# A change to a kernel

A Trainium2 kernel in raw Bass. Each change is traced through the code before it is run; then its result is given, and at the end why.

## The inputs

From the reference program:

~~~python
D_MODEL = 1024
BATCH = 1
SEQ = 1024
DEPTH = 1
N_MIXERS = 2
N_LAYERS_A = (DEPTH + N_MIXERS - 1) // N_MIXERS
N_LAYERS_B = DEPTH // N_MIXERS
N_META = 16
D_RNN = D_MODEL
N_LRU_BLOCKS = 4
LRU_BLOCK = D_RNN // N_LRU_BLOCKS
CONV_WIDTH = 4
LRU_C = 8.0
HEAD_DIM = 64
N_Q_HEADS = D_MODEL // HEAD_DIM
N_KV_HEADS = 4
Q_PER_KV = N_Q_HEADS // N_KV_HEADS
WINDOW = 128
QKV_WIDTH = (N_Q_HEADS + 2 * N_KV_HEADS) * HEAD_DIM
N_BUCKETS = 32
MAX_EXACT = N_BUCKETS // 2
MAX_DISTANCE = WINDOW
N_EXPERTS = 64
TOP_K = 8
N_GROUPS = 8
TOPK_GROUPS = 4
D_EXPERT = 256
D_SHARED = 256
ROUTED_SCALE = 2.5
EXPERT_BLOCK = 256
ALPHA = (2 * DEPTH) ** 0.25
BETA = (8 * DEPTH) ** -0.25
LN_EPS = 1e-5
kernel_name = "hybrid_rglru_swa_sink_moe_deepnorm"
_drawn_inputs = setup_inputs
def setup_inputs(seed: int = 0) -> dict:
    key = jax.random.key(seed)
    ks = jax.random.split(key, 24)
    f32 = jnp.float32
    nrm = lambda k, s, sc: jax.random.normal(k, s, f32) * sc
    u = jax.random.uniform(ks[8], (N_LAYERS_A, D_RNN), f32, minval=0.9, maxval=0.999)
    s8 = u ** (1.0 / LRU_C)
    a_param = jnp.log(s8) - jnp.log1p(-s8)
    return {
        "x": nrm(ks[0], (BATCH, SEQ, D_MODEL), 1.0),
        "meta_tokens": nrm(ks[1], (N_META, D_MODEL), 1.0),
        "rg_w_in": nrm(ks[2], (N_LAYERS_A, D_MODEL, 2 * D_RNN), D_MODEL ** -0.5),
        "rg_b_in": nrm(ks[3], (N_LAYERS_A, 2 * D_RNN), 0.01),
        "rg_conv_w": nrm(ks[4], (N_LAYERS_A, CONV_WIDTH, D_RNN), CONV_WIDTH ** -0.5),
        "rg_conv_b": nrm(ks[5], (N_LAYERS_A, D_RNN), 0.01),
        "rg_w_gates": nrm(ks[6], (N_LAYERS_A, N_LRU_BLOCKS, LRU_BLOCK, 2 * LRU_BLOCK), LRU_BLOCK ** -0.5),
        "rg_b_gates": nrm(ks[7], (N_LAYERS_A, N_LRU_BLOCKS, 2 * LRU_BLOCK), 0.01),
        "rg_a_param": a_param,
        "rg_w_out": nrm(ks[9], (N_LAYERS_A, D_RNN, D_MODEL), D_RNN ** -0.5 * BETA),
        "attn_w_qkv": nrm(ks[10], (N_LAYERS_B, D_MODEL, QKV_WIDTH), D_MODEL ** -0.5),
        "attn_sinks": nrm(ks[11], (N_LAYERS_B, N_Q_HEADS), 1.0),
        "attn_w_o": nrm(ks[12], (N_LAYERS_B, N_Q_HEADS * HEAD_DIM, D_MODEL), (N_Q_HEADS * HEAD_DIM) ** -0.5 * BETA),
        "rel_bias_table": nrm(ks[13], (N_BUCKETS, N_Q_HEADS), 0.5),
        "ln_gain": 1.0 + nrm(ks[14], (DEPTH, 2, D_MODEL), 0.02),
        "ln_bias": nrm(ks[15], (DEPTH, 2, D_MODEL), 0.02),
        "router_w": nrm(ks[16], (DEPTH, D_MODEL, N_EXPERTS), D_MODEL ** -0.5),
        "router_bias": nrm(ks[17], (DEPTH, N_EXPERTS), 0.01),
        "expert_w_gu": nrm(ks[18], (DEPTH, N_EXPERTS, D_MODEL, 2 * D_EXPERT), D_MODEL ** -0.5),
        "expert_w_down": nrm(ks[19], (DEPTH, N_EXPERTS, D_EXPERT, D_MODEL), D_EXPERT ** -0.5 * BETA),
        "shared_w_gu": nrm(ks[20], (DEPTH, D_MODEL, 2 * D_SHARED), D_MODEL ** -0.5),
        "shared_w_down": nrm(ks[21], (DEPTH, D_SHARED, D_MODEL), D_SHARED ** -0.5 * BETA),
    }
def setup_inputs(seed=0):
    import zlib
    import numpy as np
    out = dict(_drawn_inputs(seed))
    spreads = {}
    factors = {'rg_b_gates': 16.76}
    for name, (base, spread) in spreads.items():
        noise = np.random.default_rng([zlib.crc32(name.encode()), seed]).standard_normal(out[name].shape)
        drawn = base * np.exp(spread * noise) if base else spread * noise
        out[name] = __import__('jax').numpy.asarray(drawn.astype(out[name].dtype))
    for name, factor in factors.items():
        out[name] = (out[name] * factor).astype(out[name].dtype)
    return out
~~~

## The kernel

This version passes the check below. Parts that the changes do not touch are left out, as marked.

~~~python
import concourse.bass as bass
import numpy as np
from concourse import mybir
from concourse.alu_op_type import AluOpType as ALU
ACT = mybir.ActivationFunctionType
AX = mybir.AxisListType.X
F32 = mybir.dt.float32
F32R = mybir.dt.float32r
BF16 = mybir.dt.bfloat16
I32 = mybir.dt.int32
U32 = mybir.dt.uint32
P = 128
D = 1024
KT = D // P
N_META = 16
SEQ = 1024
L = N_META + SEQ
CHUNK = 348
LP = 3 * CHUNK
TILES = -(-L // P)
ROWS = [min(P, L - i * P) for i in range(TILES)]
LRU_BLOCKS = 4
LB = D // LRU_BLOCKS
LT = LB // P
CONV = 4
LRU_C = 8.0
EARLY = KT - LT
AHEAD = 2
E = 64
TOP_K = 8
GROUPS = 8
GSIZE = E // GROUPS
TOP_GROUPS = 4
F = 256
FT = F // P
ROUTED_SCALE = 2.5
ALPHA = 2.0 ** 0.25
LN_EPS = 1e-5
BIG = 3e38
SQ = 32
NQ = P // SQ
QD = D // NQ
REST = (36, 0)
BLOCK = tuple(P + r for r in REST)
GB = tuple(-(-n // SQ) for n in BLOCK)
LO = 64
assert max(REST) <= LO
# ... lines 48 to 54 stand in the diff
assert GB[0] + (MORE_MAX - 1) * NQ <= SLOTS
HALF = E // 2
# ... lines 57 to 63 left out
DOWNS = tuple(4 if r else 2 for r in REST)
# ... lines 65 to 67 left out
C_BIN, C_CW, C_CB, C_BG, C_AP = 0, 16, 48, 56, 72
# ... lines 69 to 73 left out
    def at(self, name, offset, shape, dtype):
        return self.nc.alloc_sbuf_tensor_at(name, list(shape), dtype, offset=self.base + offset)
class Chain:
    def __init__(self, eng, sem):
        self.eng, self.sem, self.n = eng, sem, 0
    def step(self, ins):
        self.n += 1
        ins.then_inc(self.sem, 1)
        self.eng.wait_ge(self.sem, self.n)
# ... lines 83 to 86 left out
def build(nc, hT, h_rows, w_in, chan, w_gates, w_out, ln, router_w, router_b, w_gu, w_down,
          sh_gu, sh_down, out):
    m = SbufMap(nc)
    sem = lambda name: nc.alloc_semaphore(name)
    bank = nc.alloc_psum_tensor("bank", [P, 8, 512], F32)
    h1_rows = nc.dram_tensor("h1_rows", (L, D), F32).ap()
    h1_quarters = h1_rows.rearrange("t (q f) -> (t q) f", q=NQ)
    expert_list = nc.dram_tensor("expert_list", (LIST, 2), F32).ap()
    routed_rows = nc.dram_tensor("routed_rows", (ALL_ROWS, D), F32).ap()
    sched_dram = nc.dram_tensor("sched_dram", (P, 4), I32).ap()
# ... lines 97 to 101 left out
    iota_e = m.at("iota_e", o + 1280, [P, E], F32)
# ... lines 103 to 105 left out
    rank_f = m.at("rank_f", o + 1824, [P, 2, TOP_K], F32)
    pick = m.at("pick", o + 1600, [P, 2, 6], F32)
    block_id = m.at("block_id", o + 2112, [P, 1], F32)
    block_id_i = m.at("block_id_i", o + 2144, [P, 1], I32)
# ... lines 110 to 116 stand in the diff
    par = m.at("par", o + 5056, [P, C_N], F32)
    lru_coef = m.at("lru_coef", o + 5376, [P, 2, KT], F32)
    sp_tmp = m.at("sp_tmp", o + 5440, [P, 4, KT], F32)
    stats = m.at("stats", o + 5568, [P, 2, 6], F32)
    mv = m.at("mv", o + 5632, [P, 2], F32)
    rstd = m.at("rstd", o + 5664, [P, 2], F32)
    mask = m.at("mask", o + 5696, [P, E], BF16)
# ... lines 124 to 128 left out
    from_row = [m.at(f"from_row{j}", o + 5312 + 32 * j, [P, 6], I32) for j in range(2)]
# ... lines 130 to 156 left out
    h_in = m.at("h_in", 83200, [P, D], F32)
    hot = m.at("hot", 87296, [P, TOP_K, E], F32)
    picked = m.at("picked", 89344, [P, TOP_K, E], F32)
    ln_b = m.at("ln_b", 91392, [P, 2, D], F32)
    rw = m.at("rw", 209600, [P, KT, E], F32)
    scores = m.at("scores", o + 1024, [P, E], F32)
    choice = m.at("choice", 66432, [P, E], F32)
    top_of = m.at("top_of", 66176, [P, GROUPS, 8], F32)
    small = m.at("small", 211648, [P, 10, 8], F32)
    idx_u = m.at("idx_u", 211968, [P, 2, 8], U32)
    ghot = m.at("ghot", 212032, [P, TOP_GROUPS, GROUPS], F32)
    expert = m.at("expert", 212160, [P, TOP_K], F32)
    h1T = m.at("h1T", 132992, [P, KT, LP], F32)
    h1 = m.at("h1", 166432, [P, TILES, D], F32)
# ... lines 171 to 178 left out
    lists = m.at("lists", 66816, [P, LINE, 2], F32)
# ... lines 180 to 189 left out
    sched_i = m.at("sched_i", 127776, [P, 6], I32)
    ranked = m.at("ranked", 127808, [P, 5, E], F32)
    ranked_i = m.at("ranked_i", 127808, [P, 5, E], I32)
# ... lines 193 to 222 left out
    z_hi_ready, z_lo_ready = sem("z_hi_ready"), sem("z_lo_ready")
    dve_steps, pool_n = [], [0]
    cols = lambda i: slice(i * P, i * P + ROWS[i])
# ... lines 226 to 248 left out
    with nc.Block() as block:
# ... lines 250 to 289 left out
        def _(pool):
# ... lines 291 to 307 left out
            s.step(pool.iota(block_id_i[:, :], pattern=[[1, 1]], base=0, channel_multiplier=1))
# ... lines 309 to 314 stand in the diff
            pool.memset(blank[:, :], 0.0).then_inc(blank_ready, 1)
# ... lines 316 to 461 left out
        def _(dve):
            s = Chain(dve, dve_step)
            dve.wait_ge(pool_step, 1)
            for k in range(KT):
                dve.wait_ge(hT_hi_ready, k + 1)
                dve.tensor_tensor(hT_lo[:, k, :], hT_raw[:, k, :], hT_hi[:, k, :].bitcast(F32),
                                  ALU.subtract).then_inc(hT_lo_ready, 1)
            dve.wait_ge(places_ready, 1)
            dve.tensor_scalar(lane_i[:, :], block_id_i[:, :], 2, 3, ALU.logical_shift_right,
# ... lines 471 to 482 stand in the diff
            v = sp_tmp[:, 3, :]
# ... lines 484 to 539 left out
            dve_steps.append(s.n)
# ... lines 541 to 548 stand in the diff
    h1_stored = sem("h1_stored")
    place_ready, listed = sem("place_ready"), sem("listed")
    pool_steps = pool_n[0]
    sh_loaded = sem("sh_loaded")
# ... lines 553 to 558 stand in the diff
    from_ready, of_step, of_ready = sem("from_ready"), sem("of_step"), sem("of_ready")
# ... lines 560 to 567 left out
    def loads(i, j):
# ... lines 569 to 575 stand in the diff
    y_rest_ready = sem("y_rest_ready")
    sp_pass, pool_pass, pe_pass = sem("sp_pass"), sem("pool_pass"), sem("pe_pass")
    dve_pass = sem("dve_pass")
    def blocks_to_run(eng):
# ... lines 580 to 585 stand in the diff
            for b in range(2):
# ... lines 587 to 589 left out
    with nc.Block() as block:
        @block.sync
        def _(sp):
            for i, r in enumerate(ROWS):
                if i == TILES - 1:
                    sp.wait_ge(z_lo_ready, AHEAD + TILES)
# ... lines 596 to 600 left out
                if i == 0:
                    sp.dma_start(ln_b[:, :, :], ln[0:2, :].unsqueeze(0).to_broadcast([P, 2, D])
                                 ).then_inc(b_loaded, 16)
                    sp.dma_start(rw[:, :, :], router_w.rearrange("(k p) e -> p k e", p=P)
                                 ).then_inc(b_loaded, 16)
                    sp.dma_start(rbias[:, :], router_b.to_broadcast([P, E])).then_inc(b_loaded, 16)
                if i >= 1:
                    sp.wait_ge(norm_ready, i)
                    sp.dma_start(h1_rows[cols(i - 1), :], h1[0:ROWS[i - 1], i - 1, :]
                                 ).then_inc(h1_stored, 16)
# ... lines 611 to 623 stand in the diff
                             w_gu[bass.ds(e, 1), :, f].rearrange("o p k c -> p (o k) c")
                             ).then_inc(wgu_loaded[j % 2][f], 16)
            def load_wd(i, j):
                e = of_block(sp, i + j, 1, E - 1)
# ... lines 628 to 642 stand in the diff
                         ).then_inc(sdn_loaded, 16)
            sp.dma_start(ln_f[:, :, :], ln[2:4, :].unsqueeze(0).to_broadcast([P, 2, D])
                         ).then_inc(lnf_loaded, 16)
# ... lines 646 to 651 stand in the diff
# ... lines 652 to 658 left out
        def _(pool):
            s = Chain(pool, pool_step)
            s.n = pool_steps
            pool.memset(h1T[:, :, L:LP], 0.0).then_inc(z_clear, 1)
            pool.wait_ge(list_cleared, 16)
            def enlist(i):
                r = ROWS[i]
                pool.wait_ge(place_ready, i + 1)
                for j in range(TOP_K):
                    pool.indirect_dma_start(
# ... lines 669 to 690 stand in the diff
# ... lines 691 to 693 left out
                for g in range(GB[b]):
                    pool.indirect_dma_start(
# ... lines 696 to 702 stand in the diff
            fetch(0, 0)
            fetch(0, 1)
# ... lines 705 to 710 stand in the diff
# ... lines 711 to 719 left out
                for half, r in enumerate((P, REST[b])[0:STORES[b]]):
                    pool.indirect_dma_start(
# ... lines 722 to 724 left out
                        in_=ysb[b][0:r, half, :], in_offset=None, compute_op=ALU.add
# ... lines 726 to 741 stand in the diff
                if i == 0:
                    pe.wait_ge(consts_ready, 1)
                if i:
                    pe.wait_ge(h1T_moved, i)
                for k in range(KT):
                    mm = pe.transpose(bank[:, 4 + k // 4, (k % 4) * P:(k % 4) * P + r],
                                      h1[0:r, i, k * P:(k + 1) * P], ident[0:r, 0:r])
                mm.then_inc(turned, 1)
            def logits(i):
                r = ROWS[i]
                pe.wait_ge(h1T_moved, i + 1)
                if i == 0:
                    pe.wait_ge(b_loaded, 48)
                if i >= 2:
                    pe.wait_ge(rank_read, i - 1)
                for k in range(KT):
                    mm = pe.matmul(bank[0:r, 6 + i % 2, 0:E], h1T[:, k, cols(i)], rw[:, k, :],
                                   start=(k == 0), stop=(k == KT - 1))
                mm.then_inc(logits_ready, 1)
            def rank(i):
                r = ROWS[i]
                pe.wait_ge(mask_ready, i + 1)
                pe.matmul(bank[0:r, 6 + i % 2, E:2 * E], ones[:, 0:r], cum[:, i % 2, :],
                          start=True, stop=False)
                pe.matmul(bank[0:r, 6 + i % 2, E:2 * E], tri[0:r, 0:r], mask[0:r, :],
                          start=False, stop=True).then_inc(rank_ready, 1)
            def shared_up(f, half, c):
                if f and c == 0:
                    pe.wait_ge((sh_act, sh_ready)[half], f)
                for k in range(KT):
                    mm = pe.matmul(bank[:, 3 * half + c, 0:CHUNK],
                                   sgu[:, k, half * F + f * P:half * F + (f + 1) * P],
                                   h1T[:, k, c * CHUNK:(c + 1) * CHUNK],
# ... lines 775 to 814 stand in the diff
                pe.sem_inc(pe_pass, 1)
                for f in range(FT):
                    pe.wait_ge(wgu_loaded[b][f], loads(i, j))
                    pe.sem_inc(pe_pass, 1)
                    pe.wait_ge(hid_ready, (i + j) * FT + f + 1)
                    for half in range(2):
                        c = half * P
                        for k in range(KT):
                            mm = pe.matmul(bank[:, 2 * f + half, 0:BLOCK[b]],
# ... lines 824 to 826 left out
            def down(i, j):
                t, b = i + j, j % 2
                for k in range(FT):
# ... lines 830 to 834 left out
                    for c in range(2):
# ... lines 836 to 841 left out
                        if last:
                            mm.then_inc(down_done, 1)
                    for c in range(2 if REST[b] else 0):
# ... lines 845 to 848 left out
                        mm = pe.matmul(bank[:, 6 + c, :], hid_hi[b][:, k, P:2 * P], w[c][1],
                                       start=False, stop=last)
# ... lines 851 to 856 stand in the diff
                down(i, j)
        @block.scalar
        def _(act):
            def split_z(i):
                r = ROWS[i]
                if i >= 2:
                    act.wait_ge(mix_ready, i - 1)
# ... lines 864 to 905 stand in the diff
                for k in range(FT):
# ... lines 907 to 923 left out
        def _(dve):
            s = Chain(dve, dve_step)
            s.n = dve_steps[-1]
            def split_z(i):
                r = ROWS[i]
                k = slice(EARLY if i < AHEAD else 0, KT)
                dve.wait_ge(z_hi_ready, AHEAD + i + 1)
                dve.tensor_tensor(z_lo[i % 2][:, k, 0:r], zT[:, k, cols(i)],
                                  z_hi[i % 2][:, k, 0:r].bitcast(F32), ALU.subtract
                                  ).then_inc(z_lo_ready, 1)
            def norm_begin(i):
                r = ROWS[i]
                dve.wait_ge(mix_ready, i + 1)
                dve.wait_ge(h_loaded, 16 * (i + 1))
# ... lines 938 to 961 stand in the diff
                for g in range(GROUPS):
                    ins = dve.max(top_of[0:r, g, :], choice[0:r, g * GSIZE:(g + 1) * GSIZE])
# ... lines 964 to 992 stand in the diff
                s.step(dve.reciprocal(sm(8)[:, 2:3], sm(8)[:, 1:2]))
# ... lines 994 to 1002 stand in the diff
                dve.tensor_tensor(
                    picked[0:r, :, :], hot[0:r, :, :],
                    bank[0:r, 6 + i % 2, E:2 * E].unsqueeze(1).to_broadcast([r, TOP_K, E]),
                    ALU.mult).then_inc(rank_read, 1)
                dve.wait_ge(rank_read, i + 1)
                if i + 1 < TILES:
                    s.step(dve.tensor_tensor(cum[:, (i + 1) % 2, :], cum[:, i % 2, :],
                                             mask[:, :], ALU.add))
                s.step(dve.tensor_reduce(small[0:r, 9, :], picked[0:r, :, :], AX, ALU.add))
                low, high = rank_i[0:r, 0, :], rank_i[0:r, 1, :]
                s.step(dve.tensor_scalar(rank_f[0:r, 0, :], small[0:r, 9, :], BLOCK[0] - 0.5,
                                         float(SKIP), ALU.is_gt, ALU.mult))
# ... lines 1015 to 1049 stand in the diff
                                     ALU.subtract).then_inc(sched_ready, 1)
            dve.wait_ge(sched_ready, 1)
            for g in range(0, E, 8):
                s.step(dve.max(srt[:, g:g + 8], key))
                if g + 8 < E:
                    s.step(dve.match_replace(key, srt[:, g:g + 8], key, -BIG))
# ... lines 1056 to 1096 stand in the diff
                                    (y_act, 1), (y_dve, YS[1]), (ysb_free, 1), (hid_ready, FT)):
                dve.sem_inc(done_sem, count)
# ... lines 1099 to 1114 stand in the diff
                dve.wait_ge(of_step, t * 2 + 1)
# ... lines 1116 to 1119 left out
            def turn(i, j):
                b = j % 2
                dve.wait_ge(gathered[b], loads(i, j) * GB[b])
                dve.transpose(xT[b][:, :, :].rearrange("p k (g a) -> p k g a", a=SQ),
                              xg[b][:, :, :].rearrange("p g (k c) -> p k g c", c=SQ)
                              ).then_inc(xT_ready, 1)
            def hidden(i, j, f):
# ... lines 1127 to 1135 left out
                dve.wait_ge(hid_step, t * 2 * FT + 2 * f + 2)
                low = dve.tensor_tensor(hid_lo[b][:, f, :], hid[:, f, 0:P],
                                        hid_hi[b][:, f, 0:P].bitcast(F32), ALU.subtract)
                if REST[b]:
                    low = dve.tensor_tensor(hid_hi[b][:, f, P + LO:P + LO + REST[b]],
# ... lines 1141 to 1152 stand in the diff
            turn(0, 0)
# ... lines 1154 to 1161 stand in the diff
                    dve.wait_ge(wd_hi_ready, t * FT + k + 1)
# ... lines 1163 to 1191 left out
    sh_down_done, sh_read, summed = sem("sh_down_done"), sem("sh_read"), sem("summed")
# ... lines 1193 to 1311 left out
~~~

## The check

Each version is built for the chip and then run in the instruction-level simulator with its race detector on. The run must end, and the outputs must be finite and agree with the reference within bounds. A version can fail by a data race, a semaphore race, a deadlock, NaN or inf, wrong values, a read of memory that it has not written, or a refusal by the build. The simulator fills memory that was never written with NaN and refuses most reads of bytes that still belong to an earlier tile.

## Change 1, to the kernel above

~~~diff
--- before.py
+++ after.py
@@ -48,7 +48,9 @@
 SLOTS = 36
 SKIP = GB[0] * SQ - BLOCK[0]
 MORE_MAX = -(-(L + SKIP - P) // P)
-LINE = (E + 1) * SLOTS
+COLS = E + 1
+LINE = COLS * SLOTS
+FIRST = GB[0] * COLS
 LIST = SQ * LINE
 LIST_COLS = LIST // P
 assert LIST % P == 0 and P == 4 * SQ and GB[1] == NQ
@@ -110,7 +112,9 @@
     lane_i = m.at("lane_i", o + 2464, [P, 1], I32)
     lane = m.at("lane", o + 2496, [P, 1], F32)
     of_pair = m.at("of_pair", o + 2528, [P, 4], F32)
-    pair = lambda k: of_pair[:, k:k + 1]
+    extra, eps = of_pair[:, 0:1], of_pair[:, 1:2]
+    nmean = m.at("nmean", o + 2240, [P, 2], F32)
+    sum_sq = m.at("sum_sq", o + 2272, [P, 1], F32)
     place = m.at("place", o + 2176, [P, TILES, TOP_K], I32)
     rbias = m.at("rbias", o + 2752, [P, E], F32)
     sched_row = m.at("sched_row", o + 3008, [1, 4 * P], I32)
@@ -309,6 +313,7 @@
             s.step(pool.tensor_copy(iota_e[:, :], iota_e_i[:, :]))
             s.step(pool.tensor_copy(block_id[:, :], block_id_i[:, :]))
             s.step(pool.memset(cum[:, 0, :], 0.0))
+            s.step(pool.memset(eps, LN_EPS))
             pool.iota(pads_i[:, :], pattern=[[1, LIST_COLS]], base=0,
                       channel_multiplier=LIST_COLS).then_inc(places_ready, 1)
             pool.memset(pads[:, :, 1], 0.0).then_inc(pads_ready, 1)
@@ -471,12 +476,7 @@
                               ALU.logical_shift_left)
             s.step(dve.tensor_scalar(pads_i[:, :], pads_i[:, :], 7, None, ALU.bitwise_and))
             s.step(dve.tensor_copy(lane[:, :], lane_i[:, :]))
-            s.step(dve.tensor_scalar(pair(0), block_id[:, :], -float(HALF), None, ALU.add))
-            s.step(dve.tensor_scalar(pair(1), block_id[:, :], HALF - 0.5, None, ALU.is_gt))
-            s.step(dve.tensor_scalar(pair(2), block_id[:, :], HALF - 0.5, None, ALU.is_lt))
-            s.step(dve.tensor_scalar(pair(3), pair(1), float(E * SLOTS), None, ALU.mult))
-            s.step(dve.scalar_tensor_tensor(pair(2), block_id[:, :], float(HALF), pair(2),
-                                            ALU.add, ALU.mult))
+            s.step(dve.tensor_scalar(extra, block_id[:, :], -float(HALF), None, ALU.add))
             dve.tensor_scalar(pads[:, :, 0], pads_i[:, :], lane[:, 0:1], float(L), ALU.add,
                               ALU.add).then_inc(pads_ready, 1)
             a, e, r, q2 = par[:, C_AP:C_AP + KT], sp_tmp[:, 0, :], sp_tmp[:, 1, :], sp_tmp[:, 2, :]
@@ -541,8 +541,9 @@
     b_loaded = sem("b_loaded")
     h_loaded, h_used = sem("h_loaded"), sem("h_used")
     z_clear = sem("z_clear")
-    mix_ready, var_ready, std_ready = sem("mix_ready"), sem("var_ready"), sem("std_ready")
-    centred, norm_ready = sem("centred"), sem("norm_ready")
+    mix_ready, mean_ready, std_ready = sem("mix_ready"), sem("mean_ready"), sem("std_ready")
+    sum_ready, norm_ready = sem("sum_ready"), sem("norm_ready")
+    scores_read = sem("scores_read")
     turned, h1T_moved = sem("turned"), sem("h1T_moved")
     logits_ready, scores_ready = sem("logits_ready"), sem("scores_ready")
     mask_ready, rank_ready, rank_read = sem("mask_ready"), sem("rank_ready"), sem("rank_read")
@@ -553,6 +554,7 @@
     count_ready = sem("count_ready")
     sched_ready, sched_stored, sched_loaded = (sem("sched_ready"), sem("sched_stored"),
                                                sem("sched_loaded"))
+    first_ready = sem("first_ready")
     sh_up, sh_act, sh_ready = sem("sh_up"), sem("sh_act"), sem("sh_ready")
     hid_clear = sem("hid_clear")
     up_done, down_done = sem("up_done"), sem("down_done")
@@ -569,7 +571,7 @@
         return i * 8 + j // 2 * 16 + 16
     wgu_loaded = [[sem(f"wgu_loaded{j}_{f}") for f in range(FT)] for j in range(2)]
     wd_loaded = [sem(f"wd_loaded{j}") for j in range(2)]
-    lists_loaded = sem("lists_loaded")
+    lists_loaded, lists_rest_loaded = sem("lists_loaded"), sem("lists_rest_loaded")
     gathered = [sem(f"gathered{j}") for j in range(2)]
     wd_hi_ready, wd_lo_ready = sem("wd_hi_ready"), sem("wd_lo_ready")
     lnf_loaded, sdn_loaded = sem("lnf_loaded"), sem("sdn_loaded")
@@ -580,6 +582,9 @@
         return eng.value_load(sched_i[0:1, 4:5], min_val=E, max_val=T_MAX)
     def of_block(eng, t, what, top):
         return eng.value_load(sched_row[0:1, bass.ds(t * 2 + what, 1)], min_val=0, max_val=top)
+    def groups_of(eng, t, b):
+        at = of_block(eng, t, 0, (SLOTS - GB[b]) * COLS + E)
+        return lists[:, bass.ds(at, GB[b], COLS), :]
     def steps(eng):
         n = eng.value_load(sched_i[0:1, 5:6], min_val=E - 4, max_val=T_MAX - 4)
         with eng.Fori(0, n, 2) as i:
@@ -611,13 +616,7 @@
             i = TILES - 1
             sp.wait_ge(norm_ready, TILES)
             sp.dma_start(h1_rows[cols(i), :], h1[0:ROWS[i], i, :]).then_inc(h1_stored, 16)
-            sp.wait_ge(sched_ready, 3)
-            sp.dma_start(sched_dram, sched_i[:, 0:4]).then_inc(sched_stored, 16)
-            sp.wait_ge(sched_stored, 16)
-            sp.dma_start(sched_row[:, :], sched_dram.rearrange("(o b) c -> o (b c)", o=1)
-                         ).then_inc(sched_loaded, 16)
-            sp.wait_ge(sched_loaded, 16)
-            sp.wait_ge(listed, 16 * TILES * TOP_K)
+            sp.wait_ge(first_ready, 1)
             def load_wgu(i, j, f):
                 e = of_block(sp, i + j, 1, E - 1)
                 sp.dma_start(wgu[j % 2][:, f, :, :],
@@ -628,15 +627,16 @@
                 sp.dma_start(wd_raw[j % 2][:, :, :],
                              w_down[bass.ds(e, 1)].rearrange("o p k c -> p (o k) c")
                              ).then_inc(wd_loaded[j % 2], 16)
-            for q in range(NQ):
-                sp.dma_start(lists[q * SQ:(q + 1) * SQ, :, :],
-                             expert_list.rearrange("(a c) w -> a c w", a=SQ)
-                             ).then_inc(lists_loaded, 16)
             load_wgu(0, 0, 0)
             load_wgu(0, 0, 1)
             load_wd(0, 0)
             load_wgu(0, 1, 0)
             load_wgu(0, 1, 1)
+            sp.wait_ge(listed, 16 * TILES * TOP_K)
+            for q in range(NQ):
+                sp.dma_start(lists[q * SQ:(q + 1) * SQ, FIRST:, :],
+                             expert_list.rearrange("(a c) w -> a c w", a=SQ)[:, FIRST:, :]
+                             ).then_inc(lists_rest_loaded, 16)
             sp.wait_ge(sh_up, 2 * FT)
             load_wd(0, 1)
             sp.dma_start(sdn[:, :, :], sh_down.rearrange("(k p) c -> p k c", p=P)
@@ -646,6 +646,7 @@
             for f in range(FT):
                 sp.wait_ge(up_done, UPS + 2 * f + 2)
                 load_wgu(0, 2, f)
+            sp.wait_ge(sched_loaded, 16)
             for i, j, more in steps(sp):
                 for f in range(FT if more >= 3 else 0):
                     sp.wait_ge(up_done, (i + j) * UPS + 2 * UPS + 2 * f + 2)
@@ -669,22 +670,15 @@
                         out=expert_list,
                         out_offset=bass.IndirectOffsetOnAxis(ap=place[0:r, i, j:j + 1], axis=0),
                         in_=entry[0:r, i, j, :], in_offset=None).then_inc(listed, 16)
-            for i, r in enumerate(ROWS):
-                pool.wait_ge(centred, i + 1)
-                if i == 0:
-                    pool.wait_ge(b_loaded, 48)
-                s.step(pool.tensor_tensor(h1[0:r, i, :], h1[0:r, i, :], ln_b[0:r, 0, :], ALU.mult))
-                pool.tensor_tensor(h1[0:r, i, :], h1[0:r, i, :], ln_b[0:r, 1, :], ALU.add
-                                   ).then_inc(norm_ready, 1)
-                if i >= 3:
-                    enlist(i - 3)
+            for i in range(TILES - 2):
+                enlist(i)
             pool.wait_ge(z_lo_ready, AHEAD + TILES)
             pool.wait_ge(norm_ready, TILES)
             for b in range(2):
                 pool.memset(hid_hi[b][:, :, :].bitcast(F32), 0.0).then_inc(hid_clear, 1)
                 pool.memset(hid_lo[b][:, :, :].bitcast(F32), 0.0).then_inc(hid_clear, 1)
                 pool.memset(xg[b][:, :, :], 0.0).then_inc(xg_clear, 1)
-            for i in range(TILES - 3, TILES):
+            for i in range(TILES - 2, TILES):
                 enlist(i)
             pool_n[0] = s.n
             def fetch(i, j):
@@ -696,7 +690,6 @@
                         out=xg[b][:, g, :], out_offset=None, in_=h1_quarters,
                         in_offset=bass.IndirectOffsetOnAxis(ap=from_row[b][:, g:g + 1], axis=0),
                         bounds_check=NQ * L - 1, oob_is_err=False).then_inc(gathered[b], 16)
-            pool.wait_ge(sched_loaded, 16)
             pool.wait_ge(routed_cleared, 16)
             pool.wait_ge(h1_stored, 16 * TILES)
             pool.wait_ge(xg_clear, 2)
@@ -705,6 +698,7 @@
             for j in range(2, 4):
                 pool.wait_ge(xT_ready, j - 1)
                 fetch(0, j)
+            pool.wait_ge(sched_loaded, 16)
             for i, j, more in steps(pool):
                 t, b = i + j, j % 2
                 if more >= 4:
@@ -726,16 +720,18 @@
                         ).then_inc(y_stored[b], 16)
         @block.tensor
         def _(pe):
-            def mix(i):
-                if i >= 2:
-                    pe.wait_ge(h_used, i - 1)
-                pe.wait_ge(z_hi_ready, AHEAD + i + 1)
-                pe.wait_ge(z_lo_ready, AHEAD + i + 1)
-                for k in range(EARLY if i < AHEAD else 0, KT):
+            def mix(i, ks):
+                if ks[0] in (0, EARLY):
+                    if i >= 2:
+                        pe.wait_ge(h_used, i - 1)
+                    pe.wait_ge(z_hi_ready, AHEAD + i + 1)
+                    pe.wait_ge(z_lo_ready, AHEAD + i + 1)
+                for k in ks:
                     if i == 0:
                         wait_wout(pe, k)
                     mm = mix_product(pe, i, k)
-                mm.then_inc(mix_ready, 1)
+                if ks[-1] == KT - 1:
+                    mm.then_inc(mix_ready, 1)
             def turn(i):
                 r = ROWS[i]
                 pe.wait_ge(norm_ready, i + 1)
@@ -775,40 +771,43 @@
                                    start=(k == 0), stop=(k == KT - 1))
                 if c == 2:
                     mm.then_inc(sh_up, 1)
-            for i in range(TILES + 3):
-                if i < TILES:
-                    mix(i)
-                if i == TILES:
-                    pe.wait_ge(sh_loaded, 16)
-                    pe.wait_ge(h_used, TILES)
-                    for c in range(2):
-                        shared_up(0, 0, c)
-                if i == 2:
-                    turn(0)
-                if 2 <= i <= TILES:
-                    turn(i - 1)
-                if 0 <= i - 2 < TILES:
-                    logits(i - 2)
-                if i == TILES + 1:
-                    pe.wait_ge(h1T_moved, TILES)
-                    for half, c in ((0, 2), (1, 0), (1, 1)):
-                        shared_up(0, half, c)
-                if i == TILES + 2:
-                    shared_up(0, 1, 2)
-                    shared_up(1, 0, 0)
-                if 0 <= i - 3:
-                    rank(i - 3)
+            for i in range(AHEAD):
+                mix(i, range(EARLY, KT))
+            mix(2, range(2))
+            turn(0)
+            mix(2, range(2, EARLY))
+            turn(1)
+            mix(2, range(EARLY, KT))
+            logits(0)
+            logits(1)
+            rank(0)
+            for i in range(3, TILES):
+                mix(i, range(5))
+                turn(i - 1)
+                mix(i, range(5, KT))
+                logits(i - 1)
+                rank(i - 2)
+            pe.wait_ge(sh_loaded, 16)
+            pe.wait_ge(h_used, TILES)
+            shared_up(0, 0, 0)
+            turn(TILES - 1)
+            shared_up(0, 0, 1)
+            logits(TILES - 1)
+            rank(TILES - 2)
+            pe.wait_ge(h1T_moved, TILES)
+            shared_up(0, 0, 2)
+            shared_up(0, 1, 0)
+            rank(TILES - 1)
             r, t = ROWS[-1], TILES - 1
-            pe.wait_ge(rank_read, TILES)
             pe.matmul(bank[:, 7, 0:E], ones[:, :], cum[:, t % 2, :], start=True, stop=False)
             pe.matmul(bank[:, 7, 0:E], ones[0:r, :], mask[0:r, :], start=False, stop=True
                       ).then_inc(count_ready, 1)
-            for half, c in ((0, 1), (0, 2), (1, 0), (1, 1), (1, 2)):
-                shared_up(1, half, c)
+            for f, half, c in ((0, 1, 1), (0, 1, 2), (1, 0, 0), (1, 0, 1), (1, 0, 2),
+                               (1, 1, 0), (1, 1, 1), (1, 1, 2)):
+                shared_up(f, half, c)
             pe.wait_ge(sh_act, FT)
             pe.wait_ge(sh_ready, FT)
             pe.wait_ge(sched_ready, 1)
-            pe.wait_ge(sched_loaded, 16)
             def up(i, j):
                 b = j % 2
                 pe.wait_ge(xT_ready, i + j + 1)
@@ -851,6 +850,7 @@
                         if last:
                             mm.then_inc(down_done, 1)
             up(0, 0)
+            pe.wait_ge(sched_loaded, 16)
             for i, j, more in steps(pe):
                 if more:
                     up(i, j + 1)
@@ -864,42 +864,71 @@
                 k = slice(EARLY if i < AHEAD else 0, KT)
                 act.activation(z_hi[i % 2][:, k, 0:r], zT[:, k, cols(i)], ACT.Copy
                                ).then_inc(z_hi_ready, 1)
+            def deviation(i):
+                r = ROWS[i]
+                junk = h1[0:r, i + 1, :] if i + 1 < TILES else h_in[0:r, :]
+                act.wait_ge(mean_ready, i + 1)
+                act.activation(junk, h1[0:r, i, :], ACT.Square, bias=nmean[0:r, 1:2],
+                               accum_out=sum_sq[0:r, :]).then_inc(sum_ready, 1)
+                act.wait_ge(sum_ready, i + 1)
+                act.activation(rstd[0:r, 0:1], sum_sq[0:r, :], ACT.Sqrt, scale=1.0 / D,
+                               bias=eps[0:r, :]).then_inc(std_ready, 1)
+            def move_turned(t):
+                r = ROWS[t]
+                act.wait_ge(turned, t + 1)
+                if t == 0:
+                    act.wait_ge(z_clear, 1)
+                act.activation(h1T[:, :, cols(t)],
+                               bank[:, 4:6, :].rearrange("p b (k t) -> p (b k) t", t=P)[:, :, 0:r],
+                               ACT.Copy).then_inc(h1T_moved, 1)
+            def score(t):
+                r = ROWS[t]
+                act.wait_ge(logits_ready, t + 1)
+                if t:
+                    act.wait_ge(scores_read, t)
+                act.activation(scores[0:r, :], bank[0:r, 6 + t % 2, 0:E], ACT.Sigmoid
+                               ).then_inc(scores_ready, 1)
             split_z(0)
             split_z(1)
-            for i in range(TILES + 2):
+            deviation(0)
+            split_z(2)
+            deviation(1)
+            split_z(3)
+            move_turned(0)
+            move_turned(1)
+            score(0)
+            score(1)
+            for i in range(2, TILES):
+                deviation(i)
                 if i + 2 < TILES:
                     split_z(i + 2)
-                if i < TILES:
-                    r = ROWS[i]
-                    act.wait_ge(var_ready, i + 1)
-                    act.activation(rstd[0:r, 0:1], rstd[0:r, 0:1], ACT.Sqrt).then_inc(std_ready, 1)
-                if 0 <= i - 1 < TILES:
-                    t, r = i - 1, ROWS[i - 1]
-                    act.wait_ge(turned, t + 1)
-                    if t == 0:
-                        act.wait_ge(z_clear, 1)
-                    act.activation(h1T[:, :, cols(t)],
-                                   bank[:, 4:6, :].rearrange("p b (k t) -> p (b k) t", t=P)[:, :, 0:r],
-                                   ACT.Copy).then_inc(h1T_moved, 1)
-                if 0 <= i - 2:
-                    t, r = i - 2, ROWS[i - 2]
-                    act.wait_ge(logits_ready, t + 1)
-                    if t:
-                        act.wait_ge(mask_ready, t)
-                    act.activation(scores[0:r, :], bank[0:r, 6 + t % 2, 0:E], ACT.Sigmoid
-                                   ).then_inc(scores_ready, 1)
-            for f in range(FT):
+                move_turned(i)
+                score(i)
+            def gate(f):
                 act.wait_ge(sh_up, 2 * f + 1)
                 act.activation(rows3(sg[:, f, :]), bank[:, 0:3, 0:CHUNK], ACT.Silu
                                ).then_inc(sh_act, 1)
+            gate(0)
+            act.wait_ge(listed, 16 * TILES * TOP_K)
+            for q in range(NQ):
+                act.dma_start(lists[q * SQ:(q + 1) * SQ, 0:FIRST, :],
+                              expert_list.rearrange("(a c) w -> a c w", a=SQ)[:, 0:FIRST, :]
+                              ).then_inc(lists_loaded, 16)
+            act.wait_ge(sched_ready, 3)
+            act.dma_start(sched_dram[HALF:, :], sched_i[HALF:, 0:4]).then_inc(sched_stored, 16)
+            act.wait_ge(sched_stored, 16)
+            act.dma_start(sched_row[:, 4 * HALF:],
+                          sched_dram[HALF:, :].rearrange("(o b) c -> o (b c)", o=1)
+                          ).then_inc(sched_loaded, 16)
+            gate(1)
             def silu(i, j, f):
                 act.wait_ge(up_done, (i + j) * UPS + UPS + 2 * f + 1)
                 act.activation(gact[:, f, 0:BLOCK[j % 2]], bank[:, 2 * f, 0:BLOCK[j % 2]], ACT.Silu
                                ).then_inc(silu_ready, 1)
             act.wait_ge(h1_stored, 16 * TILES)
-            act.wait_ge(sched_loaded, 16)
             silu(0, 0, 0)
             silu(0, 0, 1)
+            act.wait_ge(sched_loaded, 16)
             for i, j, more in steps(act):
                 t, b = i + j, j % 2
                 act.wait_ge(wd_loaded[b], loads(i, j))
@@ -938,24 +967,23 @@
                 dve.scalar_tensor_tensor(
                     h1[0:r, i, :].rearrange("p (b n) -> p b n", b=2),
                     h_in[0:r, :].rearrange("p (b n) -> p b n", b=2), ALPHA,
-                    bank[0:r, 2 * (i % 2):2 * (i % 2) + 2, :], ALU.mult, ALU.add
-                    ).then_inc(h_used, 1)
+                    bank[0:r, 2 * (i % 2):2 * (i % 2) + 2, :], ALU.mult, ALU.add,
+                    accum_out=nmean[0:r, 0:1]).then_inc(h_used, 1)
                 dve.wait_ge(h_used, i + 1)
-                s.step(dve.bn_stats(stats[0:r, 0, :], h1[0:r, i, 0:512]))
-                s.step(dve.bn_stats(stats[0:r, 1, :], h1[0:r, i, 512:D]))
-                s.step(dve.bn_aggr(mv[0:r, :], stats[0:r, :, :]))
-                dve.tensor_scalar(rstd[0:r, 0:1], mv[0:r, 1:2], LN_EPS, None, ALU.add
-                                  ).then_inc(var_ready, 1)
+                dve.tensor_scalar(nmean[0:r, 1:2], nmean[0:r, 0:1], -1.0 / D, None, ALU.mult
+                                  ).then_inc(mean_ready, 1)
             def norm_end(i):
-                r = ROWS[i]
+                r, x = ROWS[i], h1[0:ROWS[i], i, :]
+                if i == 0:
+                    dve.wait_ge(b_loaded, 48)
                 dve.wait_ge(std_ready, i + 1)
-                s.step(dve.reciprocal(rstd[0:r, 1:2], rstd[0:r, 0:1]))
-                dve.tensor_scalar(h1[0:r, i, :], h1[0:r, i, :], mv[0:r, 0:1], rstd[0:r, 1:2],
-                                  ALU.subtract, ALU.mult).then_inc(centred, 1)
+                dve.reciprocal(rstd[0:r, 1:2], rstd[0:r, 0:1])
+                s.step(dve.scalar_tensor_tensor(x, x, nmean[0:r, 1:2], ln_b[0:r, 0, :],
+                                                ALU.add, ALU.mult))
+                dve.scalar_tensor_tensor(x, x, rstd[0:r, 1:2], ln_b[0:r, 1, :],
+                                         ALU.mult, ALU.add).then_inc(norm_ready, 1)
             def route(i):
                 r = ROWS[i]
-                if i == 0:
-                    dve.wait_ge(b_loaded, 48)
                 sm = lambda j: small[0:r, j, :]
                 dve.wait_ge(scores_ready, i + 1)
                 s.step(dve.tensor_tensor(choice[0:r, :], scores[0:r, :], rbias[0:r, :], ALU.add))
@@ -964,29 +992,27 @@
                 s.step(ins)
                 s.step(dve.tensor_tensor(sm(0), top_of[0:r, :, 0], top_of[0:r, :, 1], ALU.add))
                 s.step(dve.max(sm(1), sm(0)))
-                s.step(dve.max_index(idx_u[0:r, 0, :], sm(1), sm(0)))
-                s.step(dve.tensor_copy(sm(2), idx_u[0:r, 0, :]))
-                s.step(dve.tensor_tensor(
-                    ghot[0:r, :, :],
-                    iota_e[0:r, 0:GROUPS].unsqueeze(1).to_broadcast([r, TOP_GROUPS, GROUPS]),
-                    sm(2)[:, 0:TOP_GROUPS].unsqueeze(2).to_broadcast([r, TOP_GROUPS, GROUPS]),
-                    ALU.is_equal))
-                s.step(dve.tensor_reduce(sm(3), ghot[0:r, :, :].rearrange("p j g -> p g j"), AX,
+                s.step(dve.memset(sm(1)[:, TOP_GROUPS:], -BIG))
+                s.step(dve.match_replace(sm(2), sm(1), sm(0), BIG))
+                s.step(dve.tensor_scalar(sm(4), sm(2), BIG / 2, -BIG, ALU.is_lt, ALU.mult))
+                by_group = choice[0:r, :].rearrange("p (g m) -> p g m", g=GROUPS)
+                s.step(dve.tensor_tensor(by_group, by_group,
+                                         sm(4).unsqueeze(2).to_broadcast([r, GROUPS, GSIZE]),
                                          ALU.add))
-                s.step(dve.tensor_scalar(sm(4), sm(3), -1.0, BIG, ALU.add, ALU.mult))
-                by_group = choice[0:r, :].rearrange("p (g m) -> p g m", g=GROUPS)
-                wide = lambda v: v.unsqueeze(2).to_broadcast([r, GROUPS, GSIZE])
-                s.step(dve.tensor_tensor(by_group, by_group, wide(sm(3)), ALU.mult))
-                s.step(dve.tensor_tensor(by_group, by_group, wide(sm(4)), ALU.add))
                 s.step(dve.max(sm(5), choice[0:r, :]))
                 s.step(dve.max_index(idx_u[0:r, 1, :], sm(5), choice[0:r, :]))
+                s.step(dve.match_replace(choice[0:r, :], sm(5), choice[0:r, :], BIG))
+                dve.tensor_scalar(mask[0:r, :], choice[0:r, :], BIG / 2, None, ALU.is_gt
+                                  ).then_inc(mask_ready, 1)
                 s.step(dve.tensor_copy(expert[0:r, :], idx_u[0:r, 1, :]))
                 s.step(dve.tensor_tensor(
                     hot[0:r, :, :], iota_e[0:r, :].unsqueeze(1).to_broadcast([r, TOP_K, E]),
                     expert[0:r, :].unsqueeze(2).to_broadcast([r, TOP_K, E]), ALU.is_equal))
-                s.step(dve.tensor_tensor(
+                dve.tensor_tensor(
                     picked[0:r, :, :], hot[0:r, :, :],
-                    scores[0:r, :].unsqueeze(1).to_broadcast([r, TOP_K, E]), ALU.mult))
+                    scores[0:r, :].unsqueeze(1).to_broadcast([r, TOP_K, E]), ALU.mult
+                    ).then_inc(scores_read, 1)
+                dve.wait_ge(scores_read, i + 1)
                 s.step(dve.tensor_reduce(sm(7), picked[0:r, :, :], AX, ALU.add))
                 s.step(dve.tensor_reduce(sm(8)[:, 0:1], sm(7), AX, ALU.add))
                 s.step(dve.tensor_scalar(sm(8)[:, 1:2], sm(8)[:, 0:1], 1e-20, None, ALU.add))
@@ -994,9 +1020,6 @@
                 s.step(dve.tensor_scalar(entry[0:r, i, :, 1].bitcast(F32), sm(7),
                                          sm(8)[:, 2:3], ROUTED_SCALE,
                                          ALU.mult, ALU.mult))
-                with nc.allow_low_precision(reason="at most one 1 is summed"):
-                    dve.tensor_reduce(mask[0:r, :], hot[0:r, :, :].rearrange("p j e -> p e j"),
-                                      AX, ALU.add).then_inc(mask_ready, 1)
             def places(i):
                 r = ROWS[i]
                 dve.wait_ge(rank_ready, i + 1)
@@ -1015,35 +1038,43 @@
                 s.step(dve.tensor_tensor(low, small[0:r, 9, :], rank_f[0:r, 0, :], ALU.add))
                 s.step(dve.tensor_scalar(high, low, 5, None, ALU.logical_shift_right))
                 s.step(dve.tensor_scalar(low, low, SQ - 1, None, ALU.bitwise_and))
-                s.step(dve.scalar_tensor_tensor(rank_f[0:r, 0, :], low, float(LINE), high,
-                                                ALU.mult, ALU.add))
-                dve.scalar_tensor_tensor(place[0:r, i, :], expert[0:r, :], float(SLOTS),
+                s.step(dve.scalar_tensor_tensor(rank_f[0:r, 0, :], low, float(LINE),
+                                                expert[0:r, :], ALU.mult, ALU.add))
+                dve.scalar_tensor_tensor(place[0:r, i, :], high, float(COLS),
                                          rank_f[0:r, 0, :], ALU.mult, ALU.add
                                          ).then_inc(place_ready, 1)
             dve.wait_ge(consts_ready, 1)
             split_z(0)
             split_z(1)
-            for i in range(TILES + 3):
+            for i in range(2):
+                norm_begin(i)
+                norm_end(i)
+                split_z(i + 2)
+            for i in range(2, TILES):
+                norm_begin(i)
+                if i >= 3:
+                    places(i - 3)
+                if i == 2:
+                    route(0)
+                norm_end(i)
                 if i + 2 < TILES:
                     split_z(i + 2)
-                if i < TILES:
-                    norm_begin(i)
-                if 0 <= i - 3:
-                    places(i - 3)
-                if i < TILES:
-                    norm_end(i)
-                if 0 <= i - 2 < TILES:
+                if i >= 3:
                     route(i - 2)
+            places(TILES - 3)
+            route(TILES - 2)
+            places(TILES - 2)
+            route(TILES - 1)
+            places(TILES - 1)
             dve_steps.append(s.n)
             def gate_shared(f):
                 dve.wait_ge(sh_act, f + 1)
                 dve.wait_ge(sh_up, 2 * f + 2)
                 dve.tensor_tensor(rows3(sh[:, f, :]), rows3(sg[:, f, :]), bank[:, 3:6, 0:CHUNK],
                                   ALU.mult).then_inc(sh_ready, 1)
-            gate_shared(0)
             key, srt, expert_of, tokens, more, ends = (cnt[:, j, :] for j in range(6))
             code, low, one, done, part = (ranked[:, j, :] for j in range(5))
-            code_i, low_i = ranked_i[:, 0, :], ranked_i[:, 1, :]
+            code_i, low_i, more_i = ranked_i[:, 0, :], ranked_i[:, 1, :], ranked_i[:, 3, :]
             sc = lambda j: sched[:, j:j + 1]
             dve.wait_ge(count_ready, 1)
             dve.scalar_tensor_tensor(key, bank[:, 7, 0:E], float(E), iota_e[:, :], ALU.mult,
@@ -1056,41 +1087,38 @@
             s.step(dve.tensor_scalar(code_i, srt, float(E - 1), None, ALU.add))
             s.step(dve.tensor_scalar(low_i, code_i, E - 1, None, ALU.bitwise_and))
             s.step(dve.tensor_scalar(expert_of, low_i, -1.0, float(E - 1), ALU.mult, ALU.add))
+            dve.tensor_copy(sched_row[:, 0:4 * HALF].rearrange("o (p b w) -> o b p w", b=2, w=2),
+                            expert_of[0:1, :].rearrange("o (b p) -> o b p", b=2).unsqueeze(3
+                                ).to_broadcast([1, 2, HALF, 2])).then_inc(first_ready, 1)
             s.step(dve.tensor_scalar(low_i, code_i, 6, None, ALU.logical_shift_right))
             s.step(dve.tensor_scalar(part, low_i, BLOCK[0] + 0.5, float(SKIP), ALU.is_gt, ALU.mult))
-            dve.scalar_tensor_tensor(tokens[:, 0:HALF], low_i[:, 0:HALF],
-                                     float(P - GB[0] * SQ), part[:, 0:HALF], ALU.add, ALU.add)
-            s.step(dve.tensor_tensor(tokens[:, HALF:E], low_i[:, HALF:E], part[:, HALF:E],
-                                     ALU.add))
+            s.step(dve.scalar_tensor_tensor(more_i[:, 0:HALF], low_i[:, 0:HALF],
+                                            float(2 * P - 1 - GB[0] * SQ), part[:, 0:HALF],
+                                            ALU.add, ALU.add))
+            s.step(dve.scalar_tensor_tensor(more_i[:, HALF:E], low_i[:, HALF:E], float(P - 1),
+                                            part[:, HALF:E], ALU.add, ALU.add))
             s.step(dve.memset(one, 1.0))
-            s.step(dve.tensor_scalar(more, tokens, float(P), None, ALU.is_gt))
-            for k in range(2, MORE_MAX + 1):
-                s.step(dve.scalar_tensor_tensor(more, tokens, float(k * P), more, ALU.is_gt,
-                                                ALU.add))
+            s.step(dve.tensor_scalar(more_i, more_i, 7, None, ALU.logical_shift_right))
+            s.step(dve.tensor_scalar(more, more_i, -1.0, 0.0, ALU.add, ALU.max))
             s.step(dve.tensor_tensor_scan(ends, one, more, 0.0, ALU.mult, ALU.add))
+            gate_shared(0)
             s.step(dve.tensor_scalar(sched_i[:, 4:5], ends[:, E - 1:E], 2.0, float(E), ALU.mult,
                                      ALU.add))
             s.step(dve.tensor_scalar(sched_i[:, 5:6], sched_i[:, 4:5], 4, None, ALU.subtract))
-            s.step(dve.tensor_scalar(low[:, 0:HALF], iota_e[:, 0:HALF], block_id[:, 0:1], None,
-                                     ALU.is_equal))
-            s.step(dve.tensor_tensor(low[:, 0:HALF], low[:, 0:HALF], expert_of[:, 0:HALF],
-                                     ALU.mult))
-            s.step(dve.tensor_reduce(sc(1), low[:, 0:HALF], AX, ALU.add))
-            s.step(dve.scalar_tensor_tensor(sc(0), sc(1), float(SLOTS), pair(3), ALU.mult, ALU.add))
-            s.step(dve.tensor_scalar(done, ends, pair(0), None, ALU.is_le))
+            s.step(dve.tensor_scalar(done, ends, extra, None, ALU.is_le))
             s.step(dve.tensor_reduce(sc(4), done, AX, ALU.add))
             s.step(dve.tensor_tensor(part, more, done, ALU.mult))
             s.step(dve.tensor_reduce(sc(5), part, AX, ALU.add))
-            s.step(dve.tensor_scalar(sc(5), pair(0), sc(5), float(NQ), ALU.subtract, ALU.mult))
+            s.step(dve.tensor_scalar(sc(5), extra, sc(5), float(NQ), ALU.subtract, ALU.mult))
             s.step(dve.tensor_scalar(sc(6), sc(4), HALF - 0.5, float(GB[0] - NQ), ALU.is_lt,
                                      ALU.mult))
             s.step(dve.tensor_scalar(sc(6), sc(6), sc(5), float(NQ), ALU.add, ALU.add))
-            s.step(dve.tensor_tensor(sc(6), sc(6), pair(1), ALU.mult))
-            s.step(dve.tensor_tensor(sc(4), sc(4), pair(2), ALU.add))
             s.step(dve.tensor_scalar(done, iota_e[:, :], sc(4), None, ALU.is_equal))
             s.step(dve.tensor_tensor(part, done, expert_of, ALU.mult))
             s.step(dve.tensor_reduce(sc(3), part, AX, ALU.add))
-            s.step(dve.scalar_tensor_tensor(sc(2), sc(3), float(SLOTS), sc(6), ALU.mult, ALU.add))
+            s.step(dve.scalar_tensor_tensor(sc(2), sc(6), float(COLS), sc(3), ALU.mult, ALU.add))
+            s.step(dve.memset(sc(0), float(E)))
+            s.step(dve.memset(sc(1), 0.0))
             s.step(dve.tensor_copy(sched_i[:, 0:4], sched[:, 0:4]))
             dve.sem_inc(sched_ready, 2)
             for done_sem, count in ((up_done, UPS), (down_done, DOWNS[1]),
@@ -1099,16 +1127,14 @@
             dve_steps.append(s.n)
             def rows_from(i, j):
                 b = j % 2
-                g = of_block(dve, i + j, 0, LINE - SLOTS)
-                dve.tensor_scalar(from_row[b][:, 0:GB[b]], lists[:, bass.ds(g, GB[b]), 0],
+                dve.tensor_scalar(from_row[b][:, 0:GB[b]], groups_of(dve, i + j, b)[:, :, 0],
                                   float(NQ), quarter[:, 0:1], ALU.mult, ALU.add
                                   ).then_inc(from_ready, 1)
             def rows_of(i, j):
                 t, b = i + j, j % 2
-                g = of_block(dve, t, 0, LINE - SLOTS)
                 dve.tensor_tensor(
                     picks[:, :, :, 0:GB[b]],
-                    lists[:, bass.ds(g, GB[b]), :].rearrange("p g w -> p w g").unsqueeze(1
+                    groups_of(dve, t, b).rearrange("p g w -> p w g").unsqueeze(1
                         ).to_broadcast([P, 2, 2, GB[b]]),
                     pick[:, :, 0:GB[b]].unsqueeze(2).to_broadcast([P, 2, 2, GB[b]]), ALU.mult
                     ).then_inc(of_step, 1)
@@ -1141,12 +1167,10 @@
                                             hid[:, f, P:n], hid_hi[b][:, f, P:n].bitcast(F32),
                                             ALU.subtract)
                 low.then_inc(hid_ready, 1)
-            for f in range(1, FT):
-                gate_shared(f)
             dve.wait_ge(h1_stored, 16 * TILES)
-            dve.wait_ge(sched_loaded, 16)
             dve.wait_ge(hid_clear, 4)
             dve.wait_ge(lists_loaded, 16 * NQ)
+            dve.wait_ge(first_ready, 1)
             rows_from(0, 0)
             rows_from(0, 1)
             rows_of(0, 0)
@@ -1154,8 +1178,11 @@
             rows_from(0, 2)
             turn(0, 1)
             rows_from(0, 3)
+            gate_shared(1)
             hidden(0, 0, 0)
             hidden(0, 0, 1)
+            dve.wait_ge(lists_rest_loaded, 16 * NQ)
+            dve.wait_ge(sched_loaded, 16)
             for i, j, more in steps(dve):
                 t, b = i + j, j % 2
                 for k in range(FT):
~~~

### Trace

1. Hunks in order.
- List layout: `COLS`, `FIRST`. A list line becomes slot-major, `slot*COLS + expert`.
- Small buffers: `pair` gives way to `extra` and `eps` inside `of_pair`. New `nmean` at `o + 2240` and `sum_sq` at `o + 2272`.
- Pool setup: memset of `eps`. DVE setup: only `extra` is computed.
- Semaphores: `mean_ready`, `sum_ready`, `scores_read`, `first_ready`, `lists_rest_loaded`.
- `groups_of`: strided dynamic slice of `lists`.
- SP: the schedule DMAs go; only the rest of `lists` is loaded there. Pool: affine work removed, `enlist` moved.
- PE: split `mix`, new order over banks 0-7.
- ACT: `deviation`, `move_turned`, `score`, and DMAs for the first part of `lists` and words 128:512 of `sched_row`.
- DVE: mean through `accum_out`, new `norm_end`, routing by `match_replace`, new place formula, schedule and loop order.

2. List constants. `GB` = (6, 4), `COLS` = 65, `LINE` = 65*36 = 2340, `FIRST` = 390. A first block reads `e + 65*g` for g up to 5, at most 64+325 = 389, inside 0:390. The largest `at` for b=0 is 30*65+64 = 2014, and 2014+5*65 = 2339 is the last entry. The place formula gives `low*2340 + expert + high*65`, which agrees with this layout.

3. Does `sched_row` hold the right first 64 blocks? DVE fills 4*32 = 128 words in order (p, b, w) from `expert_of[b*32+p]`. In slot 0 the list offset equals the expert, so both words carry it. ACT moves rows 32:128, which is 96*4 = 384 words, into 128:512. The two parts are disjoint. SP waits for `first_ready`, and every engine waits for `sched_loaded` before `steps`. This is covered.

4. Do the extra blocks stay right? For p >= 32, `sc(0)` = 64 selects blank column E and `sc(1)` = 0, as before. `sc(2)` is `sc(6)*65 + sc(3)`. Rows below 32 no longer get a correct value from `sc`, but they are not stored. Count check: for a second-half expert, old `tokens > k*128` with 129 tokens gives 1; new (129+127)>>7 = 2, minus 1 gives 1. With 0 tokens, 127>>7 = 0 and max(-1, 0) = 0. The counts agree.

5. PE and DVE order. `rank(0)` waits for `mask_ready` 1. DVE reaches `route(0)` after `norm_begin(2)`, whose `mix_ready` 3 comes from `mix(2, range(6, 8))`, issued before `rank(0)`. A middle trip, i=5: PE issues `mix(5)`, `turn(4)`, `logits(4)`, `rank(3)`. `logits(4)` needs `rank_read` 3, given by `places(2)` on DVE in trip 5, which needs only `rank(2)` from PE trip 4. No cycle appears. At the tail, `rank(8)` needs `route(8)`, which follows `places(7)`, fed by `rank(7)`. That order also holds.

6. `norm_end` issues `reciprocal` without a step, then a stepped operation that does not read `rstd[:, 1:2]`, then its reader. Is the reciprocal visible? The Trainium skill's VectorE page says one intervening DVE operation or a semaphore removes the stale read, and here the intervening operation is itself waited on. Closed.

7. `deviation(i)` writes junk into `h1[0:r, i + 1, :]`. DVE writes that row in `norm_begin(i+1)`, after `norm_end(i)` waited for `std_ready` i+1. ACT produced that after `sum_ready` i+1. Ordered.

8. Are the bytes of `nmean` and `sum_sq` free? The neighbouring line reads `place = m.at("place", o + 2176, [P, TILES, TOP_K], I32)`. L = 1040, so TILES = ceil(1040/128) = 9. Size 9*8*4 = 288 bytes, range o+2176 to o+2464, and `lane_i` starts exactly at o+2464. `nmean` covers o+2240 to o+2248, offset 64 in `place`. At 32 bytes per tile that is `place[:, 2, 0:2]`. `sum_sq` at offset 96 is `place[:, 3, 0]`. Both new tensors lie within the live place table.

9. Do their lifetimes meet? Trip i=5 on DVE runs `norm_begin(5)`, `places(2)`, `norm_end(5)`. `norm_begin(5)` writes `nmean[:, 1:2]` and raises `mean_ready` to 6. `places(2)` waits for `rank_ready` 3 and its own chain, then writes `place[0:r, 2, :]`, including the mean's bytes. ACT, in `deviation(5)`, waits for `mean_ready` 6 and reads `nmean[0:r, 1:2]` as bias. DVE does not wait for `sum_ready` or `std_ready` 6 until `norm_end(5)`, after `places(2)`. `rank_ready` 3 needs only PE `rank(2)`, whose mask comes from DVE trip 4, so it carries no order after ACT's read. The write and the read are unordered.

10. The reverse side: Pool runs `enlist(2)` after `place_ready` 3 and its indirect DMAs read `place[0:r, 2, 0]` and `[.., 1]`. DVE in trip 6 enters `norm_begin(6)` and writes `nmean` again through `accum_out`, waiting for `mix_ready` and `h_loaded` only, never `listed`. That is a second unordered pair. `sum_sq`, written by ACT in `deviation(6)`, meets DVE's `places(3)` in the same way.

11. Values suffer too. After `places(2)`, `norm_end(5)` reads `nmean[0:r, 1:2]` as the float view of a small integer, nearly zero in place of the negative mean. A place replaced by float bits could also send an indirect DMA out of bounds. Both are later in the chain than the unordered pair of step 9, which exists on every schedule because no wait joins the two.

12. Remaining places. `scores` reuse is covered by `scores_read`, raised after DVE's last read. The mask is reused only after `places(i-1)` has waited for `rank_ready`. `h_in` as junk in `deviation(8)` follows `mean_ready` 9, after DVE read `h_in`.

13. Weighing: list, schedule and queue order hold on the printed lines. The overlap of `nmean` and `sum_sq` with `place` is certain from byte arithmetic, and its first effect is an ACT read against a DVE write in trip 5 with nothing between them. Wrong values and a bad index follow behind it. The forecast is a data-race report.

Verdict before the run: it fails with a data race (chance of passing: 4 in 100).

### Result

The version deadlocked.

~~~text
DeadlockException: Deadlock detected!
simulate(): machine quiescent with 28 timeline(s) still parked — deadlock:
  core 0 I-2514: parked on SemWait { wait: SyncWait { sync_type: semaphore, id: 153, ant_name: Some("norm_ready"), wait_mode: sem_ge_imm, wait_value: Some(4), wait_reg: None }, receive_overhead_ns: 0 }
  core 0 I-2960: parked on SemWait { wait: SyncWait { sync_type: semaphore, id: 163, ant_name: Some("place_ready"), wait_mode: sem_ge_imm, wait_value: Some(2), wait_reg: None }, receive_overhead_ns: 8 }
  core 0 I-3609: parked on SemWait { wait: SyncWait { sync_type: semaphore, id: 159, ant_name: Some("mask_ready"), wait_mode: sem_ge_imm, wait_value: Some(2), wait_reg: None }, receive_overhead_ns: 29 }
  core 0 I-4640: parked on SemWait { wait: SyncWait { sync_type: semaphore, id: 154, ant_name: Some("scores_read"), wait_mode: sem_ge_imm, wait_value: Some(2), wait_reg: None }, receive_overhead_ns: 8 }
[cut]
~~~

## Trying a fix

The cut message shows waits for `norm_ready` 4, `place_ready` 2, `mask_ready` 2 and `scores_read` 2. The last is ACT in `score(2)`. `route(1)` gives it, but DVE runs `route(1)` in trip 3 after `norm_end(3)`, which waits for `std_ready` 4. ACT gives that in `deviation(3)`, queued behind `score(2)`: a cycle. SP likely holds the `norm_ready` wait, Pool `enlist(1)` the place, PE `rank(1)` the mask. The new ACT order set it off. Each later score must follow the next tile's deviation; moving it on ACT keeps DVE's order and the single `scores` buffer. Steps 8 to 10 correctly found `nmean` and `sum_sq` inside `place`; they need bytes outside it, and `mv` and `stats` are no longer used by the norm.

~~~diff
--- before.py
+++ after.py
@@ -114,6 +114,6 @@
     of_pair = m.at("of_pair", o + 2528, [P, 4], F32)
     extra, eps = of_pair[:, 0:1], of_pair[:, 1:2]
-    nmean = m.at("nmean", o + 2240, [P, 2], F32)
-    sum_sq = m.at("sum_sq", o + 2272, [P, 1], F32)
+    nmean = m.at("nmean", o + 5632, [P, 2], F32)
+    sum_sq = m.at("sum_sq", o + 5568, [P, 1], F32)
     place = m.at("place", o + 2176, [P, TILES, TOP_K], I32)
     rbias = m.at("rbias", o + 2752, [P, E], F32)
@@ -903,6 +903,8 @@
                 if i + 2 < TILES:
                     split_z(i + 2)
+                if i >= 3:
+                    score(i - 1)
                 move_turned(i)
-                score(i)
+            score(TILES - 1)
             def gate(f):
                 act.wait_ge(sh_up, 2 * f + 1)
~~~

`deviation(3)` now precedes `score(2)`, so DVE can reach `route(1)`. At the tail, `deviation(8)`, `score(7)`, `move_turned(8)` and `score(8)` match the order of PE and DVE. The moved statistics occupy bytes that the old norm wrote in the same trips, so `place` stays intact. The remaining risk is an alias in left-out lines, above all the early junk write into the next `h1` row, or another fault behind the deadlock. The printed waits make passing more likely than not. Chance of passing: 71 in 100.

The patched version passed the check.

The run confirms that the deadlock is gone and that no race is reported; the patched version was not run on a chip. The patch cures the fault: ScalarE's queue is reordered and no wait is added. It gives up `score(i)` in trip i for i from 2 to 7, yet tile i-1 is still scored a trip earlier than before the change. The move of `nmean` and `sum_sq` was not tested alone.

## Why change 1 failed

A wait in an in-order queue holds back everything behind it, so an engine must not wait for a result whose producer needs work that stands later in that same queue. This follows from the code's waits and the in-order queues.

Before the change, ScalarE ran the sigmoid for tile i-2 in trip i, behind that trip's Sqrt, and waited for `mask_ready` i-2, already raised in VectorE's trip i-1.

The Trainium skill's PSUM page calls the ScalarE and VectorE queues strict FIFO, and its hang page lists unsatisfiable semaphore waits as a cause, so a chip would hang too (not run).

The trace in hindsight. Step 5 went wrong. It closed with "No cycle appears" after following only PE and DVE, though the diff also rewrote ACT's loop and its wait. Its own middle trip, i=5, shows the pattern: in ACT's trip 4 `score(4)` needs `scores_read` 4 from `route(3)`, which DVE runs in trip 5 after `norm_end(5)`, while `deviation(5)` stands behind `score(4)`. Step 12 treated `scores_read` only as protection of the buffer and never asked whether it could be raised in time. Step 13 repeats the error where it says that the queue order holds on the printed lines.

Steps 8 to 10 are right about the bytes: `place` spans o+2176 to o+2464 and covers both new tensors. The patched version moves them to o+5632 and o+5568, so it lacks that overlap. But the first conflict needs trip 5, and DVE stops at `norm_end(3)`. The claim in step 11 that the pair exists "on every schedule" and the ranking in step 13 fail because no schedule reaches it.

To carry over. When a change shifts the tile index of work inside several engines' loops, write each engine's queue order for two adjacent trips, and follow every wait to its producer and to what stands ahead of it. Rank a memory fault only after showing that the program reaches that trip.
